# A change to a kernel

A Trainium2 kernel in raw Bass. Each change is traced through the code before it is run; then its result is given, and at the end why.

## The inputs

From the reference program:

~~~python
D_MODEL = 1024
BATCH = 1
SEQ = 1024
DEPTH = 2
DEC_BATCH = 8
DEC_SEQ = 8
PAST_LEN = 1024
PAGE_SIZE = 128
HEAD_DIM = 64
N_EVEN = (DEPTH + 1) // 2
N_ODD = DEPTH // 2
NSA_HEADS = 8
NSA_KV = 2
NSA_REP = NSA_HEADS // NSA_KV
CMP_STRIDE = 16
CMP_BLOCK = 2 * CMP_STRIDE
CMP_HIDDEN = 2 * HEAD_DIM
SEL_BLOCK = 64
N_SELECT = 16
WINDOW = 512
Q_BLOCK = 128
ROPE_DIM = HEAD_DIM // 4
ROPE_THETA = 500000.0
RWKV_HEADS = 8
RWKV_WIDTH = RWKV_HEADS * HEAD_DIM
LORA_W = 64
LORA_A = 64
LORA_G = 128
RWKV_GN_EPS = 64e-5
GLA_HEADS = 4
GLA_DK = D_MODEL // 2 // GLA_HEADS
GLA_DV = D_MODEL // GLA_HEADS
GLA_RANK = 16
GLA_TAU = 16.0
GLA_CHUNK = 64
D_FF = ((8 * D_MODEL // 3 + 255) // 256) * 256
NSA_Q = NSA_HEADS * HEAD_DIM
NSA_KVW = 3 * 2 * NSA_KV * HEAD_DIM
NSA_IN = NSA_Q + NSA_KVW + 3 * NSA_HEADS
RWKV_IN = 3 * RWKV_WIDTH + LORA_W + LORA_A + LORA_G
EVEN_IN = NSA_IN + RWKV_IN
MIX_WIDTH = NSA_Q + RWKV_WIDTH
GLA_KW = GLA_HEADS * GLA_DK
GLA_VW = GLA_HEADS * GLA_DV
~~~

The reference program's inputs, by name, type and shape:

~~~text
x_prompt: float32 [1, 1024, 1024]
x_sample: float32 [8, 8, 1024]
cache_nsa_kv: float32 [1, 80, 128, 4, 2, 64]
cache_nsa_win: float32 [1, 8, 512, 2, 2, 64]
state_rwkv: float32 [1, 8, 8, 64, 64]
state_rwkv_shift: float32 [1, 8, 1792]
state_gla: float32 [1, 8, 4, 128, 256]
page_table: int32 [8, 8]
norm_mix: float32 [2, 1024]
norm_ffn: float32 [2, 1024]
w_in_even: float32 [1, 1024, 3096]
nsa_qnorm: float32 [1, 64]
nsa_knorm: float32 [1, 3, 64]
cmp_w1: float32 [1, 2, 32, 64, 128]
cmp_w2: float32 [1, 2, 128, 64]
cmp_pe: float32 [1, 2, 32, 64]
rwkv_mu: float32 [1, 1792]
rwkv_w0: float32 [1, 512]
rwkv_wB: float32 [1, 64, 512]
rwkv_a0: float32 [1, 512]
rwkv_aB: float32 [1, 64, 512]
rwkv_gB: float32 [1, 128, 512]
rwkv_kk: float32 [1, 512]
rwkv_ka: float32 [1, 512]
rwkv_rk: float32 [1, 8, 64]
rwkv_ln_w: float32 [1, 512]
rwkv_ln_b: float32 [1, 512]
w_out_even: float32 [1, 1024, 1024]
w_in_odd: float32 [1, 1024, 3088]
gla_gate_up: float32 [1, 16, 512]
gla_gate_b: float32 [1, 512]
gla_norm: float32 [1, 256]
w_out_odd: float32 [1, 1024, 1024]
ffn_gate: float32 [2, 1024, 2816]
ffn_up: float32 [2, 1024, 2816]
ffn_down: float32 [2, 2816, 1024]
~~~

## The kernel

This version passes the check below. Parts that the changes do not touch are left out, as marked.

~~~python
from contextlib import ExitStack
import numpy as np
import concourse.bass as bass
from concourse import mybir
F32 = mybir.dt.float32
F32R = mybir.dt.float32r
I32 = mybir.dt.int32
BF16 = mybir.dt.bfloat16
ALU = mybir.AluOpType
ACT = mybir.ActivationFunctionType
AX = mybir.AxisListType.X
ds = bass.ds
P = 128
D = 1024
KT = D // P
NP = 1024
NB, SS = 8, 8
NS = NB * SS
TOK = NP + NS
HD = 64
# ... lines 21 to 24 left out
NCMP = 63
NSEL = 17
# ... lines 27 to 33 left out
def _constants():
# ... lines 35 to 61 left out
    half = 8
# ... lines 63 to 72 left out
class Signal:
    def __init__(self, nc, ctx, name):
        self.sem = ctx.enter_context(nc.semaphore(name))
# ... lines 76 to 84 left out
def allocate(nc, ctx):
    sb = lambda name, shape: ctx.enter_context(nc.sbuf_tensor(name, shape, F32))
    sem = lambda n: ctx.enter_context(nc.semaphore(n))
# ... lines 88 to 101 left out
    g.ps = ctx.enter_context(nc.psum_tensor("ps", [P, 8, 512], F32))
    return g
def allocate_mixer(g, ctx, shapes):
    sb = lambda name, shape: ctx.enter_context(g.nc.sbuf_tensor(name, shape, F32))
# ... lines 106 to 174 left out
def output_and_feed_forward(g, layer, act_in, waiting, first, w_out, gain, w_gate, w_up, w_down, const_size):
# ... lines 176 to 179 left out
    flat = lambda x: x.rearrange("p a n -> p (a n)")
    with ExitStack() as ctx:
        sb = lambda n, shape, dt=F32, on=ctx: on.enter_context(nc.sbuf_tensor(name + n, shape, dt))
# ... lines 183 to 203 left out
        def _(sp):
# ... lines 205 to 216 left out
            with sp.Fori(1, FT) as i:
                sp.wait_ge(s.gate_lo, i + F0)
                sp.dma_start(w[0][:, :, :], w_gate[ds(i, 1)].rearrange("a p k n -> (a p) k n")).then_inc(s.gate_here, 16)
                sp.wait_ge(s.up_lo, i + F0)
                sp.dma_start(w[1][:, :, :], w_up[ds(i, 1)].rearrange("a p k n -> (a p) k n")).then_inc(s.up_here, 16)
        @block.gpsimd
        def _(pool):
# ... lines 224 to 238 left out
            def add_squares(t):
                norm.squared.next(pool)
                if t >= 1:
                    pool.drain()
                    pool.tensor_tensor(sqsum, sqsum, sq, ALU.add).then_inc(norm.summed.sem, 1)
# ... lines 244 to 274 left out
        def _(pe):
            def sums(c):
                o, n = CH[c]
                pe.matmul(g.ps[:, 6 + c % 2, 0:n], g.mean[:, :], sqsum[:, o:o + n], start=True, stop=True).then_inc(norm.mean_ready.sem, 1)
            def gate(f, opening=False):
                pe.wait_ge(s.gate_lo, f + 1)
                pe.wait_ge(s.gate_out, f + 1)
                for k in range(KT):
# ... lines 283 to 285 left out
                    if opening and k == KT - 3:
                        pe.wait_ge(norm.summed.sem, (layer + 1) * (KT - 1))
# ... lines 288 to 338 left out
        def _(act):
# ... lines 340 to 353 left out
            def gained(t):
                act.wait_ge(so.out, T0 + t + 3)
                norm.rounded.mark(act.activation(fh[t][:, :], g.resid[:, t, :], ACT.Copy, scale=gain[:, t:t + 1]))
                if t >= 2:
                    act.wait_ge(norm.summed.sem, layer * (KT - 1) + t - 1)
# ... lines 359 to 408 left out
        def _(dve):
# ... lines 410 to 417 left out
            for t in range(KT):
                dve.wait_ge(so.done, T0 + t + 1)
                for c, (o, n) in enumerate(CH):
                    m = dve.tensor_tensor(g.resid[:, t, o:o + n], g.resid[:, t, o:o + n], g.ps[:, 3 * (t % 2) + c, 0:n], ALU.add)
# ... lines 422 to 429 left out
            for part, (f0, nf) in enumerate(PARTS):
                n0 = D0 + part * KT
                with dve.Fori(0, nf) as i:
# ... lines 433 to 445 left out
                    dve.tensor_copy(flat(hh[:, ds(i, 1), :]), prod[:, :])
                    dve.drain()
                    dve.tensor_tensor(flat(hl[:, ds(i, 1), :]), prod[:, :], flat(hh[:, ds(i, 1), :].bitcast(F32)), ALU.subtract)\
                       .then_inc(s.hid_ready, 1)
                    dve.drain()
                with dve.Fori(0, KT // 2) as i:
                    for t in range(2):
                        dve.wait_ge(s.down_done, 2 * i + n0 + t + 1)
                        for c, (o, n) in enumerate(CH):
                            r = flat(g.resid[:, ds(2 * i + t, 1), o:o + n])
                            m = dve.tensor_tensor(r, r, g.ps[:, 3 * t + c, 0:n], ALU.add)
                        m.then_inc(s.down_out, 1)
def nsa_project(g, d, rw):
# ... lines 459 to 465 left out
    with ExitStack() as ctx:
        sem = lambda s: ctx.enter_context(nc.semaphore("np_" + s))
        sb = lambda s, shape: ctx.enter_context(nc.sbuf_tensor("np_" + s, shape, F32))
# ... lines 469 to 477 left out
        product, squared, summed, root, scaled = sem("product"), sem("squared"), sem("summed"), sem("root"), sem("scaled")
# ... lines 479 to 482 left out
        def _(sp):
# ... lines 484 to 489 left out
            for t, R in tiles:
# ... lines 491 to 493 left out
                sp.dma_start(d.kv[t * P:t * P + R, 384:768], g.vtok[0:R, t, :]).then_inc(stored[t % 2], 16)
# ... lines 495 to 501 left out
        def _(pe):
# ... lines 503 to 526 left out
            def turn(t, R):
                pe.wait_ge(normed, t + 1)
                if t >= 1:
                    pe.wait_ge(moved, 2 * t)
                for j in range(7):
                    mm = pe.transpose(g.ps[:, 6 + j // 4, (j % 4) * P:(j % 4) * P + R], qk[t % 2][0:R, j * P:j * P + P],
                                      g.ident[0:R, 0:R])
                mm.then_inc(turned, 1)
# ... lines 535 to 538 left out
            for t, R in tiles:
                if t + 1 < 9:
                    project(*tiles[t + 1])
                turn(t, R)
        @block.scalar
        def _(act):
            def move(t, R):
                act.wait_ge(turned, t + 1)
                act.activation(g.qT[:, :, t * P:t * P + R], g.ps[:, 6, :].rearrange("p (a b) -> p a b", b=P)[:, :, 0:R], ACT.Copy, scale=0.125)\
# ... lines 548 to 552 left out
            for t, R in tiles:
                b = 3 * (t % 2)
                act.wait_ge(product, t + 1)
                if t >= 1:
                    act.wait_ge(summed, t)
                act.activation(sq[0:R, 0:512], g.ps[0:R, b, 0:512], ACT.Square)
                act.activation(sq[0:R, 512:QK], g.ps[0:R, b + 1, 0:384], ACT.Square).then_inc(squared, 1)
                act.activation(g.vtok[0:R, t, :], g.ps[0:R, b + 2, 0:384], ACT.Copy)
                act.activation(g.gates[0:R, t, :], g.ps[0:R, b + 2, 384:408], ACT.Copy).then_inc(freed_v, 1)
                act.wait_ge(summed, t + 1)
# ... lines 563 to 572 left out
        def _(dve):
            def move(t, R):
                dve.wait_ge(turned, t + 1)
                dve.tensor_copy(g.kT[:, :, t * P:t * P + R], g.ps[:, 7, 0:384].rearrange("p (a b) -> p a b", b=P)[:, :, 0:R])\
                   .then_inc(moved, 1)
            dve.wait_ge(rw_mean, 1)
            for p, o, n in rw_banks:
                dve.scalar_tensor_tensor(rw_y[:, o:o + n], p, -1.0 / HD, rw_y[:, o:o + n], ALU.mult, ALU.add)
# ... lines 581 to 587 left out
            dve.tensor_scalar(rw_y, rw_y, rw_col("lnw"), rw_col("lnb"), ALU.mult, ALU.add)
            dve.drain()
            dve.tensor_tensor(rw_y, rw_y, rw.bonus[1], ALU.add)
# ... lines 591 to 595 left out
            for t, R in tiles:
# ... lines 597 to 602 left out
                dve.tensor_reduce(rn[0:R, 1, :], sq[0:R, :].rearrange("p (h c) -> p h c", c=HD), AX, ALU.add).then_inc(summed, 1)
# ... lines 604 to 613 left out
                dve.tensor_tensor(v, v, rn[0:R, 0, :].unsqueeze(2).to_broadcast([R, H, HD]), ALU.mult).then_inc(scaled, 1)
                dve.drain()
                cos = g.rope[0:R, t, 0:8].unsqueeze(1).to_broadcast([R, H, 8])
                sin = g.rope[0:R, t, 8:16].unsqueeze(1).to_broadcast([R, H, 8])
# ... lines 618 to 623 left out
                dve.tensor_tensor(v[:, :, 8:16], rot[0:R, 2], rot[0:R, 3], ALU.add).then_inc(normed, 1)
# ... lines 625 to 628 left out
def nsa_compress(g, d):
    nc = g.nc
    with ExitStack() as ctx:
        sem = lambda s: ctx.enter_context(nc.semaphore("nc_" + s))
        sb = lambda s, shape: ctx.enter_context(nc.sbuf_tensor("nc_" + s, shape, F32))
        past = [sb(f"past{i}", [P, NB, 512]) for i in range(2)]
        rows = sb("rows", [P, 4, 4, P])
# ... lines 636 to 642 left out
        hid = sb("hid", [P, 2, NB + 2, NCMP])
        pt = ctx.enter_context(nc.sbuf_tensor("nc_pages", [1, NB * 8], I32))
        w_here, rows_here, pt_here = sem("w_here"), sem("rows_here"), sem("pt_here")
        past_here = [[sem(f"past_here{of}{i}") for i in range(2)] for of in range(2)]
# ... lines 647 to 650 left out
        def pages(eng, of):
            for s in range(4):
                if s >= 2:
                    eng.wait_ge(past_packed, 2 * (s - 2) + of + 1)
                for b in (2 * of, 2 * of + 1):
                    for i in range(8):
                        at = (4 * (s % 2) + b) * 8 + i
                        page = eng.value_load(pt[0:1, at:at + 1], min_val=0, max_val=79)
                        eng.dma_start(past[s % 2][:, 2 * b:2 * b + 2, i * 64:(i + 1) * 64],
                                      d.cache_cmp[ds(page, 1), :, 2 * (s // 2):2 * (s // 2) + 2, :].rearrange("a p g n -> (a p) g n"))\
                           .then_inc(past_here[of][s % 2], 16)
# ... lines 662 to 674 left out
        def _(pe):
# ... lines 676 to 681 left out
            for s in range(4):
                for i in range(4):
                    mm = pe.transpose(g.ps[:, s, i * P:(i + 1) * P], rows[:, i, s, :], g.ident)
                mm.then_inc(turned, 1)
            pe.wait_ge(moved, 4)
            def hidden(s):
# ... lines 688 to 691 left out
                for l in range(16):
                    w = w1[:, s // 2, l, :]
                    n0 = l // 8
                    mm = pe.matmul(g.ps[:, b, 0:504].rearrange("p (a n) -> p a n", n=NCMP), w, packed[s % 2][:, :, l % 8, n0:n0 + NCMP],
                                   start=(l == 0), stop=(l == 15))
                    if s % 2 == 0:
                        mm = pe.matmul(g.ps[:, b + 1, 0:2 * NCMP].rearrange("p (a n) -> p a n", n=NCMP), w, pairs[:, s:s + 2, l % 8, n0:n0 + NCMP],
                                       start=(l == 0), stop=(l == 15))
                mm.then_inc(h_done, 1)
            def compressed(s):
# ... lines 702 to 705 left out
                if s < 2:
                    for gr in range(2):
                        q = slice(64 * gr, 64 * gr + 64)
                        mm = pe.matmul(g.ps[q, 6, 0:252].rearrange("p (a n) -> p a n", n=NCMP), w2[:, 0, :], hid[:, s % 2, gr:8:2, :], start=True, stop=True)
                        if prompt:
                            mm = pe.matmul(g.ps[q, 7, 0:NCMP], w2[:, 0, :], hid[:, s % 2, 8 + gr, :], start=True, stop=True)
                else:
                    for b in range(10 if prompt else 8):
                        mm = pe.matmul(g.ps[0:NCMP, 4 + b // 8, 64 * (b % 8):64 * (b % 8) + 64], hid[:, s % 2, b, :], w2[:, 1, :],
# ... lines 715 to 724 left out
        def _(act):
            for s in range(4):
                for i in range(4):
                    src = d.kv[i * 256:(i + 1) * 256, :].rearrange("(p e) c -> p e c", e=2)
                    at = 384 * (s // 2) + 64 * (s % 2)
                    act.dma_start(rows[:, i, s, :].rearrange("p (e c) -> p e c", e=2), src[:, :, at:at + 64]).then_inc(rows_here, 16)
# ... lines 731 to 744 left out
        def _(dve):
            dve.memset(g.vc[:, 8, :, :], 0.0)
# ... lines 747 to 750 left out
            def pack(s):
                for of in range(2):
                    dve.wait_ge(past_here[of][s % 2], 16 * 16 * (s // 2 + 1))
                    if s >= 2:
                        dve.wait_ge(h_done, s - 1)
                    h = slice(4 * of, 4 * of + 4)
                    dve.tensor_copy(packed[s % 2][:, h, :, :], past[s % 2][:, h, :].rearrange("p a (n l) -> p a l n", l=8)).then_inc(past_packed, 1)
            pack(0)
            pack(1)
            for s in range(4):
# ... lines 761 to 763 left out
                half = slice(4 * (s % 2), 4 * (s % 2) + 4)
                if s < 2:
                    m = dve.tensor_copy(g.kcT[:, half, :], g.ps[:, 6, 0:252].rearrange("p (a n) -> p a n", n=NCMP))
                    if s == 0:
                        m = dve.tensor_copy(g.kcT[:, 8, :], g.ps[:, 7, 0:NCMP])
                else:
                    m = dve.tensor_copy(g.vc[0:NCMP, half, :, :], g.ps[0:NCMP, 4, :].rearrange("p (a x n) -> p a x n", x=2, n=HD))
                    if s == 2:
                        m = dve.tensor_copy(g.vc[0:NCMP, 8, :, :], g.ps[0:NCMP, 5, 0:P].rearrange("p (x n) -> p x n", n=HD))
                m.then_inc(c_out, 1)
def sample_buffers(g, ctx):
    nc = g.nc
    sb = lambda s, shape, dt=F32: ctx.enter_context(nc.sbuf_tensor("ns_" + s, shape, dt))
    g.past = [sb(f"past{i}", [P, 8, 2 * P]) for i in range(4)]
    g.win = [sb(f"win{i}", [P, 4, 2 * P]) for i in range(4)]
    g.pt = sb("pages", [1, NB * 8], I32)
    g.past_here = [ctx.enter_context(nc.semaphore(f"ns_past_here{i}")) for i in range(4)]
    g.newv = sb("newv", [SS, NB, 2 * P])
    g.gate = sb("gate", [P, 4, 3])
# ... lines 783 to 792 stand in the diff
    def keys(t, part):
        return list(range(t + 1)) if part == 0 else list(range(max(0, t - 4), t + 1))
    def size(y):
        t, r, part = pairs[y]
        return len(keys(t, part)) + part
    steps = [(y, a, min(4, 2 * size(y) - a)) for y in range(len(pairs)) for a in range(0, 2 * size(y), 4)]
    of_pair = [[x for x, s in enumerate(steps) if s[0] == y] for y in range(len(pairs))]
    with ExitStack() as ctx:
        sem = lambda s: ctx.enter_context(nc.semaphore("na_" + s))
        sb = lambda s, shape, dt=F32: ctx.enter_context(nc.sbuf_tensor("na_" + s, shape, dt))
        idle = g.resid[:, :, :].rearrange("p a n -> p (a n)")
        prob = [idle[:, 0:2048].rearrange("p (a n) -> p a n", n=1024), idle[:, 2048:3584].rearrange("p (a n) -> p a n", n=768)]
        probT = [idle[:, 3584:5632].rearrange("p (s n) -> p s n", n=P), idle[:, 5632:7168].rearrange("p (s n) -> p s n", n=P)]
        top = sb("top", [P, 4, 2])
        total = sb("total", [P, 4, 2])
        weight = sb("weight", [P, 4, 2])
        masks = sb("masks", [P, 3, P], BF16)
        cmpmask = sb("cmpmask", [P, 8, NCMP], BF16)
        scored, maxed, expd, scaled = sem("scored"), sem("maxed"), sem("expd"), sem("scaled")
        turned, moved = sem("turned"), sem("moved")
        masks_ready, blank, summed, stored = sem("masks_ready"), sem("blank"), sem("summed"), sem("stored")
        block = ctx.enter_context(nc.Block())
        ident, causal, window = (masks[:, x, :] for x in range(3))
        @block.sync
        def _(sp):
            sp.dma_start(g.pt[:, :], d.pages).then_inc(g.pt_here, 16)
            sp.wait_ge(g.pt_here, 16)
            for b in range(4):
                load_past(g, d, sp, b)
            sp.dma_start(g.newv[:, :, 0:2 * P], d.kv[NP:TOK, 512:768].rearrange("(b q) c -> q b c", q=SS)).then_inc(g.small_here, 16)
# ... lines 823 to 830 left out
            for b in range(4):
                sp.wait_ge(g.past_here[b], 9 * 16)
            sp.wait_ge(g.small_here, 65 * 16)
        @block.gpsimd
        def _(pool):
            for x in range(2):
                pool.memset(prob[1][:, x, 640 + NCMP:768], 0.0).then_inc(blank, 1)
        @block.tensor
        def _(pe):
            def scores(y):
                t, r, part = pairs[y]
                if y >= 1:
                    pe.wait_ge(expd, 2 * y)
                ks = keys(t, part)
                lo, n = ks[0] * P, len(ks) * P
                over = {len(ks) - 1: causal}
                if part == 1 and t >= 4:
                    over[0] = window
                f = [slice(64 * gr, 64 * gr + 64) for gr in range(2)]
                q = [g.qT[f[gr], r, t * P:t * P + P] for gr in range(2)]
                for a in range(0, n, 512):
                    m = min(512, n - a)
                    inside = [j for j in over if a <= j * P < a + m]
                    for gr in range(2):
                        mm = pe.matmul(g.ps[:, 2 * gr + a // 512, 0:m], q[gr], g.kT[f[gr], 1 + part, lo + a:lo + a + m], start=True, stop=not inside)
                for a in range(0, n, 512):
                    inside = [j for j in over if a <= j * P < a + min(512, n - a)]
                    for j in inside:
                        for gr in range(2):
                            mm = pe.matmul(g.ps[:, 2 * gr + a // 512, j * P - a:j * P - a + P], ident, over[j], start=False, stop=(j == inside[-1]))
                if part == 1:
                    out = [g.ps[:, 2 * gr + 1, 256:256 + NCMP] for gr in range(2)]
                    for gr in range(2):
                        pe.matmul(out[gr], q[gr], g.kcT[f[gr], 8, :], start=True, stop=False, skip_group_check=True)
                    for gr in range(2):
                        mm = pe.matmul(out[gr], ident, cmpmask[:, t, :], start=False, stop=True, skip_group_check=True)
                mm.then_inc(scored, 1)
            def turn(x):
                y, a, n = steps[x]
                t, r, part = pairs[y]
                m = size(y)
                pe.wait_ge(scaled, 2 * y + (a + n - 1) // m + 1)
                if x >= 2:
                    pe.wait_ge(moved, x - 1)
                for j in range(a, a + n):
                    gr, s = divmod(j, m)
                    at = 640 if part == 1 and s == m - 1 else s * P
                    mm = pe.transpose(g.ps[:, 4 + x % 2, (j - a) * P:(j - a) * P + P], prob[part][:, gr, at:at + P], g.ident)
                mm.then_inc(turned, 1)
            def values(y):
# ... lines 881 to 885 left out
                for s in range(n):
                    for gr in range(2):
                        if part == 1 and s == n - 1:
                            v = g.vc[:, 8, gr, :]
                        else:
                            v = g.vtok[:, keys(t, part)[s], (1 + part) * P + 64 * gr:(1 + part) * P + 64 * gr + 64]
                        mm = pe.matmul(g.ps[64 * gr:64 * gr + 64, 6 + t % 2, r * P:r * P + P], v, probT[part][:, gr * n + s, :],
                                       start=(part == 0 and s == 0), stop=(part == 1 and s == n - 1))
                mm.then_inc(summed, 1)
            pe.wait_ge(masks_ready, 1)
            scores(0)
            for y in range(len(pairs)):
                if y + 1 < len(pairs):
                    scores(y + 1)
                xs = of_pair[y]
                for x in xs[0:2]:
                    turn(x)
                if y >= 1:
                    values(y - 1)
                for x in xs[2:]:
                    turn(x)
            values(len(pairs) - 1)
        @block.scalar
        def _(act):
            def exponent(y, gr):
# ... lines 911 to 914 left out
                act.wait_ge(maxed, i + 1)
                if y >= 2:
                    act.wait_ge(turned, of_pair[y - 2][-1] + 1)
                x = prob[part][:, gr, :]
                s = g.ps[:, b:b + 2, :].rearrange("p a n -> p (a n)")[:, 0:n]
                a = act.activation(x[:, 0:n], s, ACT.Exp, bias=top[:, i % 4, 0:1], accum_out=total[:, i % 4, 0:1])
                if part == 1:
                    a = act.activation(x[:, 640:640 + NCMP], g.ps[:, b + 1, 256:256 + NCMP], ACT.Exp, bias=top[:, i % 4, 1:2],
                                       accum_out=total[:, i % 4, 1:2])
                a.then_inc(expd, 1)
            def move(x):
# ... lines 926 to 928 left out
                if y >= 2:
                    act.wait_ge(summed, y - 1)
                act.activation(probT[part][:, a:a + n, :], g.ps[:, 4 + x % 2, 0:n * P].rearrange("p (a b) -> p a b", b=P), ACT.Copy)\
# ... lines 932 to 945 left out
        def _(dve):
            def maxima(y, gr):
# ... lines 948 to 951 left out
                dve.wait_ge(scored, y + 1)
                if y >= 2:
                    dve.wait_ge(expd, i - 3)
                s = g.ps[:, b:b + 2, :].rearrange("p a n -> p (a n)")[:, 0:n]
                m = dve.tensor_reduce(top[:, i % 4, 0:1], s, AX, ALU.max, negate=True)
                if part == 1:
                    m = dve.tensor_reduce(top[:, i % 4, 1:2], g.ps[:, b + 1, 256:256 + NCMP], AX, ALU.max, negate=True)
                m.then_inc(maxed, 1)
            def weights(y, gr):
                t, r, part = pairs[y]
                i = 2 * y + gr
                dve.wait_ge(expd, i + 1)
                gate = lambda c: g.gates[:, t, 3 * (4 * gr + r) + c:3 * (4 * gr + r) + c + 1]
                n = len(keys(t, part)) * P
                dve.reciprocal(weight[:, i % 4, 0:1 + part], total[:, i % 4, 0:1 + part])
                dve.drain()
                x = prob[part][:, gr, :]
                m = dve.tensor_scalar(x[:, 0:n], x[:, 0:n], weight[:, i % 4, 0:1], gate(1 + part), ALU.mult, ALU.mult)
                if part == 1:
                    c = x[:, 640:640 + NCMP]
                    m = dve.tensor_scalar(c, c, weight[:, i % 4, 1:2], gate(0), ALU.mult, ALU.mult)
                m.then_inc(scaled, 1)
            def store(t):
                dve.wait_ge(summed, 8 * t + 8)
# ... lines 976 to 980 left out
            dve.tensor_copy(ident, g.ident)
            dve.tensor_copy(causal, g.causal)
            dve.tensor_copy(window, g.window)
            dve.tensor_copy(cmpmask[:, :, :], g.cmpmask).then_inc(masks_ready, 1)
            seen = g.gates[:, 0, :].rearrange("p (h c) -> p h c", c=3)[:, :, 0:1]
            dve.tensor_scalar(seen, seen, g.seen, None, ALU.mult)
            dve.drain()
            maxima(0, 0)
            maxima(0, 1)
            for y in range(len(pairs)):
                for gr in range(2):
                    weights(y, gr)
                if y % 8 == 1 and y > 8:
                    store(y // 8 - 1)
                if y + 1 < len(pairs):
                    for gr in range(2):
                        maxima(y + 1, gr)
            store(7)
def nsa_sample(g, d):
    nc = g.nc
# ... lines 1001 to 1011 stand in the diff
        imp = sb("imp", [P, 4, NSEL])
        least = sb("least", [P, 2])
# ... lines 1014 to 1029 stand in the diff
        def _(pe):
            def combos(i):
# ... lines 1032 to 1064 stand in the diff
                        mm = pe.transpose(g.ps[:, 4 + a // 4, (a % 4) * P:(a % 4) * P + P], prob[:, a * P:a * P + P], g.ident)
                    else:
                        c = 1536 + 8 * (a - 12)
                        mm = pe.transpose(g.ps[0:8, 7, (a - 12) * P:(a - 12) * P + P], prob[:, c:c + 8], g.ident)
# ... lines 1069 to 1094 stand in the diff
                act.activation(prob[:, 0:1024], g.ps[:, 0:2, :].rearrange("p a n -> p (a n)"), ACT.Exp, bias=top[:, 0:1])
                act.activation(prob[:, 1024:1536], g.ps[:, 2, :], ACT.Exp, bias=top[:, 1:2])
                act.activation(prob[:, 1536:1544], g.ps[:, 3, 0:8], ACT.Exp, bias=top[:, 0:1])
# ... lines 1098 to 1130 stand in the diff
                dve.scalar_tensor_tensor(imp[:, 2, 1:15], imp[:, 1, 1:15], least[:, 0:1], g.blkid[:, 1:15], ALU.is_equal, ALU.mult)
                dve.drain()
                dve.tensor_reduce(least[:, 1:2], imp[:, 2, 1:15], AX, ALU.max)
# ... lines 1134 to 1154 stand in the diff
                dve.tensor_copy(probT[:, 0:12, :], g.ps[:, 4:7, :].rearrange("p a (b n) -> p (a b) n", n=P))
                dve.wait_ge(turned, 2 * i + 2)
# ... lines 1157 to 1162 stand in the diff
                dve.drain()
# ... lines 1164 to 1169 stand in the diff
                        h = 4 * gr + r
                        src = g.ps[0:64, 7, 256:256 + P].rearrange("p (b s) -> p b s", b=2)[:, :, 8 * h:8 * h + 8]
# ... lines 1172 to 1177 stand in the diff
    g.kT = sb("kT", [P, KSETS, TOK])
    g.vtok = sb("vtok", [P, 9, KSETS * P])
    g.gates = sb("gates", [P, 9, 24])
    g.kcT = sb("kcT", [P, 9, NCMP])
    g.vc = sb("vc", [P, 9, 2, HD])
RWKV_GROUPS = [(0, 4), (4, 4), (8, 4), (12, 4), (16, 1)]
def rwkv_mix(g, d, late):
    nc = g.nc
    with ExitStack() as ctx:
        sb = lambda s, shape: ctx.enter_context(nc.sbuf_tensor("rw_" + s, shape, F32))
        kept = lambda s, shape: late.enter_context(nc.sbuf_tensor("rw_" + s, shape, F32, side="right"))
        two = lambda s, shape: [sb(f"{s}{i}", shape) for i in range(2)]
        idle = g.resid[:, :, :]
        ar0 = sb("ar", [P, 17, 2, 64])
        b = names(
            w=[sb("w0", [P, KT, P]), sb("w1", [P, KT, P])],
            lora=kept("lora", [P, 2, TOK]),
            lw=kept("lw", [P, 2, 512]),
# ... lines 1196 to 1217 left out
        h = signals(nc, ctx, "rh_", "scored masked tokens powers wg_ready wg_out u_ready u_out y_ready y_out s_ready s_out m8_s "
                    "lowered mixed squared rooted logged summed decayed factored spared bonus_in centered scaled shifted")
        w_here = [ctx.enter_context(nc.semaphore("rw_w_here0")), ctx.enter_context(nc.semaphore("rw_w_here1"))]
        small, st_here, stored, y_stored = (ctx.enter_context(nc.semaphore("rw_" + n)) for n in ("small", "st_here", "stored", "y_stored"))
# ... lines 1222 to 1229 left out
def rwkv_mixed(dve, g, b, i, x, out):
    x8 = x[:, NP:TOK].rearrange("p (b q) -> p b q", q=SS)
    o8 = out[:, NP:TOK].rearrange("p (b q) -> p b q", q=SS)
    dve.tensor_scalar(out[:, 0:1], x[:, 0:1], -1.0, None, ALU.mult)
    dve.tensor_tensor(o8[:, :, 1:8], x8[:, :, 0:7], x8[:, :, 1:8], ALU.subtract)
    dve.tensor_tensor(o8[:, :, 0:1], b.shift[:, i, :].unsqueeze(2), x8[:, :, 0:1], ALU.subtract)
    dve.tensor_copy(b.last[:, i, 0:8].unsqueeze(2), x8[:, :, 7:8])
    dve.tensor_copy(b.last[:, i, 8:9], x[:, NP - 1:NP])
def rwkv_features(g, d, b, s, w_here, small):
    nc = g.nc
    tiles = range(5)
    with nc.Block() as block:
# ... lines 1242 to 1281 left out
        def _(dve):
            for n, i in enumerate(tiles):
# ... lines 1284 to 1288 left out
                dve.tensor_tensor(out[:, 1:NP], x[:, 0:NP - 1], x[:, 1:NP], ALU.subtract)
                rwkv_mixed(dve, g, b, i, x, out)
                dve.drain()
                s.mixed_in.mark(dve.scalar_tensor_tensor(out, out, g.col["mu"][:, i:i + 1], x, ALU.mult, ALU.add))
def rwkv_prepare(g, d, b, s, st_here):
# ... lines 1294 to 1297 left out
    with nc.Block() as block:
# ... lines 1299 to 1335 left out
        def _(dve):
# ... lines 1337 to 1344 left out
            dve.tensor_tensor_scan(b.cum[:, :], g.scan, b.lw_[:, :], 0.0, ALU.mult, ALU.add)
# ... lines 1346 to 1351 left out
            dve.scalar_tensor_tensor(b.k[:, :], b.raw[0], 1.0, b.k[:, :], ALU.add, ALU.mult)
# ... lines 1353 to 1372 left out
            dve.tensor_copy(b.endp[0][:, 0:16].unsqueeze(2), chunked(b.e[:, 0:NP])[:, :, 63:64])
            dve.tensor_copy(b.endp[0][:, 16:24].unsqueeze(2), b.e[:, NP:TOK].rearrange("p (b q) -> p b q", q=SS)[:, :, 7:8])
            dve.memset(b.st[0][:, :], 0.0)
def rwkv_heads(g, d, b, s, w_here, st_here, stored, y_stored, filled, taken):
    nc = g.nc
    halves = [slice(0, 64), slice(64, P)]
# ... lines 1379 to 1399 left out
    mixed, squared, rooted, logged, summed, decayed = s.mixed, s.squared, s.rooted, s.logged, s.summed, s.decayed
# ... lines 1401 to 1421 left out
    with nc.Block() as block:
# ... lines 1423 to 1452 left out
        def _(pe):
            def scores(j, i):
                c0, n = RWKV_GROUPS[i]
                ar, bt, kt, v = b.ar[j % 2], b.bt[j % 2], b.kt[j % 2], b.v[j % 2]
                if i == 0 and j >= 1:
                    mixed.next(pe, 3)
                for c in range(n):
                    t = slice(64 * (c0 + c), 64 * (c0 + c) + 64)
                    art = ar[:, c0 + c, :, :].rearrange("p a t -> p (a t)")
                    for x, left in enumerate((bt, kt)):
                        for h in halves:
                            o = 256 * (c % 2) + P * x
                            pe.matmul(g.ps[h, c // 2, o:o + P], left[h, t], art[h, :], start=True, stop=True)
                    for h in halves:
                        pe.matmul(g.ps[h, 6, 64 * c:64 * c + 64], art[h, 0:64], bt[h, t], start=True, stop=True)
                for q in reversed(range(0, n, 2)):
                    m = min(2, n - q)
                    t = slice(64 * (c0 + q), 64 * (c0 + q + m))
                    if m == 2:
                        both = ar[:, c0 + q:c0 + q + 2, :, :].rearrange("p c a t -> p (c a t)")[:, 64:192]
                        pe.transpose(g.ps[:, 3 + q, 0:P], both, g.ident)
                    pe.transpose(g.ps[0:64, 3 + q, 0:P], ar[:, c0 + q, 0, :], g.ident)
                    for x, src in enumerate((bt, kt, v)):
                        mm = pe.transpose(g.ps[0:64 * m, 3 + q, P * x + P:P * x + 2 * P], src[:, t], g.ident)
                s.scored.mark(mm)
# ... lines 1478 to 1580 left out
            def decay(j, name, of):
                h = slice(0, 64) if "z" in name else slice(64, P)
# ... lines 1583 to 1848 left out
        def _(dve):
# ... lines 1850 to 1863 left out
            def inverse(j, i, level):
# ... lines 1865 to 1880 left out
                if i == 4:
                    dve.drain()
                    eight = lambda x: x.unsqueeze(1).to_broadcast([P, NB, 64])
                    rows = g.brow.unsqueeze(2).to_broadcast([P, NB, 64])
# ... lines 1885 to 1909 left out
            def mix(j, what, step):
                n = 3 * j + "krv".index(what)
                tile = RWKV_USES[5 + n]
                x, out = b.raw[n % 2], (b.k[:, :], b.r[:, :], b.v[(j + 1) % 2])["krv".index(what)]
                if step == 0:
                    for c in range(3):
                        consumed(dve, j, f"{what}{c}")
                    dve.tensor_tensor(out[:, 1:NP], x[:, 0:NP - 1], x[:, 1:NP], ALU.subtract)
                if step == 1:
                    rwkv_mixed(dve, g, b, tile, x, out)
                if step == 2:
                    dve.drain()
                    mixed.mark(dve.scalar_tensor_tensor(out, out, g.col["mu"][:, tile:tile + 1], x, ALU.mult, ALU.add))
# ... lines 1923 to 2038 left out
def gla_mix(g, d):
    nc = g.nc
    with ExitStack() as ctx:
        sb = lambda s, shape: ctx.enter_context(nc.sbuf_tensor("gl_" + s, shape, F32))
        two = lambda s, shape: [sb(f"{s}{i}", shape) for i in range(2)]
        sem = lambda s: ctx.enter_context(nc.semaphore("gl_" + s))
# ... lines 2045 to 2064 left out
def gla_heads(g, d, b, s, signal, here, small, v_here, st_here, st_stored, st8_stored, o_stored):
    nc = g.nc
    soft, shifted, exped, keys, rooted, scaled = signal.soft, signal.shifted, signal.exped, signal.keys, signal.rooted, signal.scaled
    outer, o_ready, o_out, state, kt8_ready, qe8_ready = signal.outer, signal.o_ready, signal.o_out, signal.state, signal.kt8_ready, signal.qe8_ready
# ... lines 2069 to 2096 left out
    rows = lambda t: P if t < 8 else NS
    with nc.Block() as block:
# ... lines 2099 to 2152 left out
        def _(pe):
# ... lines 2154 to 2205 left out
            for h in phases:
                n, q = h + 1, h - 1
                for x in sequence(h):
# ... lines 2209 to 2239 left out
                    if kind == "V":
# ... lines 2241 to 2243 left out
                        R = rows(t)
# ... lines 2245 to 2252 left out
                    if kind == "F":
# ... lines 2254 to 2256 left out
                        R = rows(t)
# ... lines 2258 to 2262 left out
        def _(act):
            def took(a):
                a.then_inc(s.taken_a, 1)
            def out(h, t):
                act.drain()
                o_ready.next(act)
                R = rows(t)
# ... lines 2270 to 2329 left out
        def _(dve):
# ... lines 2331 to 2410 left out
            for h in phases:
                n, q = h + 1, h - 1
                for x in sequence(h):
# ... lines 2414 to 2433 left out
                    if kind == "F":
                        R = rows(t)
# ... lines 2436 to 2475 left out
def pack(inp):
# ... lines 2477 to 2500 left out
    win = inp["cache_nsa_win"][0].reshape(NB, 4, P, 2, P)
# ... lines 2502 to 2527 left out
def kernel(**inputs):
# ... lines 2529 to 2541 left out
    rows, win = kv[:, 0:2].reshape(TOK, 4, 2, HD), kv[:, 2]
# ... lines 2543 to 2552 left out
~~~

## The check

Each version is built for the chip and then run in the instruction-level simulator with its race detector on. The run must end, and the outputs must be finite and agree with the reference within bounds. A version can fail by a data race, a semaphore race, a deadlock, NaN or inf, wrong values, a read of memory that it has not written, or a refusal by the build. The simulator fills memory that was never written with NaN and refuses most reads of bytes that still belong to an earlier tile.

## Change 1, to the kernel above

~~~diff
--- before.py
+++ after.py
@@ -783,10 +783,17 @@
     g.small_here, g.gates_out = (ctx.enter_context(nc.semaphore("ns_" + n)) for n in ("small_here", "gates_out"))
     g.pt_here = ctx.enter_context(nc.semaphore("ns_pt_here"))
 def load_past(g, d, sp, b):
+    past, win = cached_rows(g, b)
     for i in range(8):
         page = sp.value_load(g.pt[0:1, b * 8 + i:b * 8 + i + 1], min_val=0, max_val=79)
-        sp.dma_start(g.past[b % 4][:, i, :], d.cache_slc[ds(page, 1), :, :].rearrange("a p n -> (a p) n")).then_inc(g.past_here[b % 4], 16)
-    sp.dma_start(g.win[b % 4][:, :, :], d.cache_win[b]).then_inc(g.past_here[b % 4], 16)
+        sp.dma_start(past[:, i, :], d.cache_slc[ds(page, 1), :, :].rearrange("a p n -> (a p) n")).then_inc(g.past_here[b % 4], 16)
+    sp.dma_start(win, d.cache_win[b]).then_inc(g.past_here[b % 4], 16)
+def cached_rows(g, b):
+    if b in (4, 5):
+        flat = (g.vtok[:, :, :] if b == 4 else g.qT[:, :, :]).rearrange("p a n -> p (a n)")
+        return flat[:, 0:2048].rearrange("p (a n) -> p a n", n=2 * P), flat[:, 2048:3072].rearrange("p (a n) -> p a n", n=2 * P)
+    i = b if b < 4 else b - 6
+    return g.past[i][:, :, :], g.win[i][:, :, :]
 def nsa_prompt(g, d):
     nc = g.nc
     pairs = [(t, r, part) for t in range(8) for r in range(4) for part in range(2)]
@@ -1001,11 +1008,12 @@
     with ExitStack() as ctx:
         sem = lambda s: ctx.enter_context(nc.semaphore("ns_" + s))
         sb = lambda s, shape: ctx.enter_context(nc.sbuf_tensor("ns_" + s, shape, F32))
-        past, win, past_here = g.past, g.win, g.past_here
+        past, win = ([cached_rows(g, b)[x] for b in range(NB)] for x in range(2))
+        past_here = g.past_here
         newv, gate = g.newv, g.gate
         qs = sb("qs", [P, NB, 32])
         prob = sb("prob", [P, 1536 + 80])
-        probT = sb("probT", [P, 15, P])
+        probT = sb("probT", [P, 16, P])
         top = sb("top", [P, 3])
         total = sb("total", [P, 3])
         weight = sb("weight", [P, 3])
@@ -1014,16 +1022,20 @@
         o = sb("o", [P, HD])
         oT = sb("oT", [HD, P])
         queries = sem("queries")
-        scored, maxed, cmp_exp, cmp_norm, cmp_turned, cmp_moved = (sem(s) for s in
-            ("scored", "maxed", "cmp_exp", "cmp_norm", "cmp_turned", "cmp_moved"))
+        small_scored, win_scored, past_scored = sem("small_scored"), sem("win_scored"), sem("past_scored")
+        cmp_maxed, cmp_exp, cmp_norm, cmp_turned, cmp_moved = (sem(s) for s in
+            ("cmp_maxed", "cmp_exp", "cmp_norm", "cmp_turned", "cmp_moved"))
         imp_row, imp_moved, imp_sum, dropped, expd = (sem(s) for s in ("imp_row", "imp_moved", "imp_sum", "dropped", "expd"))
         turned, moved, summed, mixed, o_turned, o_out = (sem(s) for s in ("turned", "moved", "summed", "mixed", "o_turned", "o_out"))
         block = ctx.enter_context(nc.Block())
         @block.sync
         def _(sp):
+            load_past(g, d, sp, 4)
+            sp.wait_ge(queries, 1)
+            load_past(g, d, sp, 5)
             sp.dma_start(g.resid[:, :, :], d.x).then_inc(g.tokens_moved, 16)
-            for b in range(4, NB):
-                sp.wait_ge(summed, b // 2 - 1)
+            sp.wait_ge(summed, 1)
+            for b in (6, 7):
                 load_past(g, d, sp, b)
             sp.wait_ge(g.tokens_moved, 80)
         @block.tensor
@@ -1032,33 +1044,36 @@
                 for j in range(4):
                     b, gr = 2 * i + j // 2, j % 2
                     yield j, b, gr, qs[64 * gr:64 * gr + 64, b, :]
-            pe.wait_ge(queries, 1)
-            for i in range(4):
-                four = [(slice(32 * j, 32 * j + 32), slice(64 * gr, 64 * gr + 64), b, q) for j, b, gr, q in combos(i)]
+            def four(i):
+                return [(slice(32 * j, 32 * j + 32), slice(64 * gr, 64 * gr + 64), b, q) for j, b, gr, q in combos(i)]
+            def scores(i):
+                for rows, f, b, q in four(i):
+                    pe.matmul(g.ps[rows, 3, 16:16 + NCMP], q, g.kcT[f, b, :], start=True, stop=True, skip_group_check=True)
+                for x in range(1, 3):
+                    for rows, f, b, q in four(i):
+                        mm = pe.matmul(g.ps[rows, 3, 8 * x - 8:8 * x], q, g.kT[f, x, NP + 8 * b:NP + 8 * b + 8], start=True, stop=True,
+                                       skip_group_check=True)
+                mm.then_inc(small_scored, 1)
                 for b in (2 * i, 2 * i + 1):
                     pe.wait_ge(past_here[b % 4], 9 * 16 * (i // 2 + 1))
-                if i >= 1:
-                    pe.wait_ge(expd, i)
-                for rows, f, b, q in four:
-                    pe.matmul(g.ps[rows, 3, 16:16 + NCMP], q, g.kcT[f, b, :], start=True, stop=True, skip_group_check=True)
-                for x in range(1, 3):
-                    for rows, f, b, q in four:
-                        pe.matmul(g.ps[rows, 3, 8 * x - 8:8 * x], q, g.kT[f, x, NP + 8 * b:NP + 8 * b + 8], start=True, stop=True, skip_group_check=True)
-                for rows, f, b, q in four:
-                    pe.matmul(g.ps[rows, 2, :].rearrange("p (a n) -> p a n", n=P), q, win[b % 4][f, :, 0:P], start=True, stop=True)
+                for rows, f, b, q in four(i):
+                    mm = pe.matmul(g.ps[rows, 2, :].rearrange("p (a n) -> p a n", n=P), q, win[b][f, :, 0:P], start=True, stop=True)
+                mm.then_inc(win_scored, 1)
                 for half in range(2):
-                    for rows, f, b, q in four:
-                        mm = pe.matmul(g.ps[rows, half, :].rearrange("p (a n) -> p a n", n=P), q, past[b % 4][f, 4 * half:4 * half + 4, 0:P],
+                    for rows, f, b, q in four(i):
+                        mm = pe.matmul(g.ps[rows, half, :].rearrange("p (a n) -> p a n", n=P), q, past[b][f, 4 * half:4 * half + 4, 0:P],
                                        start=True, stop=True)
-                mm.then_inc(scored, 1)
+                    mm.then_inc(past_scored, 1)
+            def turn_compressed(i):
                 pe.wait_ge(cmp_norm, i + 1)
-                if i >= 1:
-                    pe.wait_ge(o_out, i)
-                pe.transpose(g.ps[0:NCMP, 4, 0:P], prob[:, 1536 + 16:1536 + 16 + NCMP], g.ident).then_inc(cmp_turned, 1)
+                pe.transpose(g.ps[0:NCMP, 3, 256:256 + P], prob[:, 1536 + 16:1536 + 16 + NCMP], g.ident).then_inc(cmp_turned, 1)
+            def importance(i):
                 pe.wait_ge(cmp_moved, i + 1)
-                pe.matmul(g.ps[:, 5, 0:NSEL], probT[0:NCMP, 14, :], g.selmap[0:NCMP, :], start=True, stop=True).then_inc(imp_row, 1)
+                pe.matmul(g.ps[:, 3, 128:128 + NSEL], probT[0:NCMP, 14 + i % 2, :], g.selmap[0:NCMP, :], start=True, stop=True,
+                          skip_group_check=True).then_inc(imp_row, 1)
                 pe.wait_ge(imp_moved, i + 1)
-                pe.matmul(g.ps[:, 5, 64:64 + NSEL], g.samerow, imp[:, 0, :], start=True, stop=True, skip_group_check=True).then_inc(imp_sum, 1)
+                pe.matmul(g.ps[:, 3, 192:192 + NSEL], g.samerow, imp[:, 0, :], start=True, stop=True, skip_group_check=True).then_inc(imp_sum, 1)
+            def turn(i):
                 pe.wait_ge(expd, i + 1)
                 for a in range(14):
                     if a < 12:
@@ -1069,26 +1084,46 @@
                     if a == 11:
                         mm.then_inc(turned, 1)
                 mm.then_inc(turned, 1)
+            def values_past(i):
                 pe.wait_ge(moved, i + 1)
                 for a in range(8):
-                    for rows, f, b, q in four:
-                        pe.matmul(g.ps[rows, 4, 0:64], probT[:, a, rows], past[b % 4][:, a, P + f.start:P + f.stop], start=(a == 0), stop=False)
-                for rows, f, b, q in four:
+                    for rows, f, b, q in four(i):
+                        pe.matmul(g.ps[rows, 4, 0:64], probT[:, a, rows], past[b][:, a, P + f.start:P + f.stop], start=(a == 0), stop=False)
+                for rows, f, b, q in four(i):
                     pe.matmul(g.ps[rows, 4, 0:64], probT[0:8, 12, rows], newv[:, b, f], start=False, stop=True)
+            def values_rest(i):
                 for a in range(4):
-                    for rows, f, b, q in four:
-                        pe.matmul(g.ps[rows, 5, 0:64], probT[:, 8 + a, rows], win[b % 4][:, a, P + f.start:P + f.stop], start=(a == 0), stop=False)
-                for rows, f, b, q in four:
+                    for rows, f, b, q in four(i):
+                        pe.matmul(g.ps[rows, 5, 0:64], probT[:, 8 + a, rows], win[b][:, a, P + f.start:P + f.stop], start=(a == 0), stop=False)
+                for rows, f, b, q in four(i):
                     pe.matmul(g.ps[rows, 5, 0:64], probT[0:8, 13, rows], newv[:, b, P + f.start:P + f.stop], start=False, stop=True)
-                for rows, f, b, q in four:
-                    mm = pe.matmul(g.ps[rows, 6, 0:64], probT[0:NCMP, 14, rows], g.vc[0:NCMP, b, f.start // 64, :], start=True, stop=True)
+                for rows, f, b, q in four(i):
+                    mm = pe.matmul(g.ps[rows, 6, 0:64], probT[0:NCMP, 14 + i % 2, rows], g.vc[0:NCMP, b, f.start // 64, :], start=True, stop=True)
                 mm.then_inc(summed, 1)
+            def turn_output(i):
                 pe.wait_ge(mixed, i + 1)
+                if i >= 1:
+                    pe.wait_ge(o_out, i)
                 pe.transpose(g.ps[0:64, 7, 256:256 + P], o[:, :], g.ident).then_inc(o_turned, 1)
+            pe.wait_ge(queries, 1)
+            scores(0)
+            turn_compressed(0)
+            importance(0)
+            for i in range(4):
+                if i >= 1:
+                    turn_output(i - 1)
+                turn(i)
+                if i + 1 < 4:
+                    scores(i + 1)
+                    turn_compressed(i + 1)
+                    importance(i + 1)
+                values_past(i)
+                values_rest(i)
+            turn_output(3)
         @block.scalar
         def _(act):
             for i in range(4):
-                act.wait_ge(maxed, i + 1)
+                act.wait_ge(cmp_maxed, i + 1)
                 act.activation(prob[:, 1552:1552 + NCMP], g.ps[:, 3, 16:16 + NCMP], ACT.Exp, bias=top[:, 2:3],
                                accum_out=total[:, 2:3]).then_inc(cmp_exp, 1)
                 act.wait_ge(dropped, i + 1)
@@ -1098,33 +1133,41 @@
                 act.activation(prob[:, 1544:1552], g.ps[:, 3, 8:16], ACT.Exp, bias=top[:, 1:2]).then_inc(expd, 1)
         @block.vector
         def _(dve):
-            part = sb("part", [P, 4])
+            part = sb("part", [P, 7])
+            blocks = sb("blocks", [P, 16])
             dve.tensor_copy(qs[:, :, :].rearrange("p b (r q) -> p b r q", q=8),
                             g.qT[:, :, NP:TOK].rearrange("p r (b q) -> p b r q", q=8)).then_inc(queries, 1)
-            for i in range(4):
-                dve.wait_ge(scored, i + 1)
+            def largest(i):
+                dve.wait_ge(small_scored, i + 1)
+                dve.tensor_reduce(top[:, 2:3], g.ps[:, 3, 16:16 + NCMP], AX, ALU.max)
                 dve.tensor_tensor(g.ps[:, 3, 0:8], g.ps[:, 3, 0:8], g.smask, ALU.add)
                 dve.tensor_tensor(g.ps[:, 3, 8:16], g.ps[:, 3, 8:16], g.smask, ALU.add)
+                dve.drain()
+                dve.tensor_scalar(top[:, 2:3], top[:, 2:3], -1.0, None, ALU.mult)
+                dve.tensor_reduce(part[:, 1:3], g.ps[:, 3, 0:16].rearrange("p (a n) -> p a n", n=8), AX, ALU.max).then_inc(cmp_maxed, 1)
+                dve.wait_ge(win_scored, i + 1)
                 dve.tensor_tensor(g.ps[:, 2, 0:8], g.ps[:, 2, 0:8], g.swmask, ALU.add)
-                dve.tensor_reduce(top[:, 2:3], g.ps[:, 3, 16:16 + NCMP], AX, ALU.max)
-                dve.drain()
-                dve.tensor_reduce(part[:, 0:1], g.ps[:, 2, :], AX, ALU.max)
-                dve.tensor_reduce(part[:, 1:2], g.ps[:, 3, 8:16], AX, ALU.max)
-                dve.drain()
-                dve.tensor_tensor(top[:, 1:2], part[:, 0:1], part[:, 1:2], ALU.max)
-                dve.drain()
-                dve.tensor_scalar(top[:, 1:3], top[:, 1:3], -1.0, None, ALU.mult).then_inc(maxed, 1)
                 dve.wait_ge(cmp_exp, i + 1)
                 dve.reciprocal(weight[:, 2:3], total[:, 2:3])
                 dve.drain()
                 c = prob[:, 1552:1552 + NCMP]
                 dve.tensor_scalar(c, c, weight[:, 2:3], None, ALU.mult).then_inc(cmp_norm, 1)
+                dve.tensor_reduce(part[:, 0:1], g.ps[:, 2, :], AX, ALU.max)
+                dve.drain()
+                dve.tensor_tensor(top[:, 1:2], part[:, 0:1], part[:, 2:3], ALU.max)
+                dve.wait_ge(past_scored, 2 * i + 1)
+                dve.tensor_reduce(blocks[:, 0:8], g.ps[:, 0, :].rearrange("p (m n) -> p m n", n=64), AX, ALU.max)
+                dve.drain()
+                dve.tensor_scalar(top[:, 1:2], top[:, 1:2], -1.0, None, ALU.mult)
+                dve.wait_ge(past_scored, 2 * i + 2)
+                dve.tensor_reduce(blocks[:, 8:16], g.ps[:, 1, :].rearrange("p (m n) -> p m n", n=64), AX, ALU.max)
+            def choose(i):
                 dve.wait_ge(cmp_turned, i + 1)
-                dve.tensor_copy(probT[0:NCMP, 14, :], g.ps[0:NCMP, 4, 0:P]).then_inc(cmp_moved, 1)
+                dve.tensor_copy(probT[0:NCMP, 14 + i % 2, :], g.ps[0:NCMP, 3, 256:256 + P]).then_inc(cmp_moved, 1)
                 dve.wait_ge(imp_row, i + 1)
-                dve.tensor_copy(imp[:, 0, :], g.ps[:, 5, 0:NSEL]).then_inc(imp_moved, 1)
+                dve.tensor_copy(imp[:, 0, :], g.ps[:, 3, 128:128 + NSEL]).then_inc(imp_moved, 1)
                 dve.wait_ge(imp_sum, i + 1)
-                dve.tensor_copy(imp[:, 1, :], g.ps[:, 5, 64:64 + NSEL])
+                dve.tensor_copy(imp[:, 1, :], g.ps[:, 3, 192:192 + NSEL])
                 dve.drain()
                 dve.tensor_reduce(least[:, 0:1], imp[:, 1, 1:15], AX, ALU.min)
                 dve.drain()
@@ -1134,21 +1177,22 @@
                 dve.drain()
                 dve.tensor_scalar(imp[:, 3, 0:16], g.blkid[:, 0:16], least[:, 1:2], NEG, ALU.is_equal, ALU.mult)
                 dve.drain()
+                dve.tensor_tensor(blocks[:, :], blocks[:, :], imp[:, 3, 0:16], ALU.add)
+                dve.drain()
+                dve.tensor_reduce(part[:, 0:1], blocks[:, :], AX, ALU.max)
+                dve.drain()
+                dve.tensor_tensor(top[:, 0:1], part[:, 0:1], part[:, 1:2], ALU.max)
+                dve.drain()
+                dve.tensor_scalar(top[:, 0:1], top[:, 0:1], -1.0, None, ALU.mult)
                 s = g.ps[:, 0:2, :].rearrange("p a (m n) -> p (a m) n", n=64)
-                dve.tensor_tensor(s, s, imp[:, 3, 0:16].unsqueeze(2).to_broadcast([P, 16, 64]), ALU.add)
-                dve.drain()
-                dve.tensor_reduce(part[:, 0:1], g.ps[:, 0:2, :].rearrange("p a n -> p (a n)"), AX, ALU.max)
-                dve.tensor_reduce(part[:, 1:2], g.ps[:, 3, 0:8], AX, ALU.max)
-                dve.drain()
-                dve.tensor_tensor(top[:, 0:1], part[:, 0:1], part[:, 1:2], ALU.max)
-                dve.drain()
-                dve.tensor_scalar(top[:, 0:1], top[:, 0:1], -1.0, None, ALU.mult).then_inc(dropped, 1)
+                dve.tensor_tensor(s, s, imp[:, 3, 0:16].unsqueeze(2).to_broadcast([P, 16, 64]), ALU.add).then_inc(dropped, 1)
+            def sums(i):
                 dve.wait_ge(expd, i + 1)
-                dve.tensor_reduce(part[:, 0:1], prob[:, 0:1024], AX, ALU.add)
-                dve.tensor_reduce(part[:, 1:2], prob[:, 1024:1536], AX, ALU.add)
-                dve.tensor_reduce(part[:, 2:4], prob[:, 1536:1552].rearrange("p (a b) -> p a b", b=8), AX, ALU.add)
-                dve.drain()
-                dve.tensor_tensor(total[:, 0:2], part[:, 0:2], part[:, 2:4], ALU.add)
+                dve.tensor_reduce(part[:, 3:4], prob[:, 0:1024], AX, ALU.add)
+                dve.tensor_reduce(part[:, 4:5], prob[:, 1024:1536], AX, ALU.add)
+                dve.tensor_reduce(part[:, 5:7], prob[:, 1536:1552].rearrange("p (a b) -> p a b", b=8), AX, ALU.add)
+                dve.drain()
+                dve.tensor_tensor(total[:, 0:2], part[:, 3:5], part[:, 5:7], ALU.add)
                 dve.drain()
                 dve.reciprocal(weight[:, 0:2], total[:, 0:2])
                 dve.wait_ge(turned, 2 * i + 1)
@@ -1157,6 +1201,7 @@
                 dve.tensor_copy(probT[0:8, 12:14, :], g.ps[0:8, 7, 0:256].rearrange("p (b n) -> p b n", n=P)).then_inc(moved, 1)
                 dve.drain()
                 dve.tensor_tensor(weight[:, 0:2], weight[:, 0:2], gate[:, i, 1:3], ALU.mult)
+            def mix(i):
                 dve.wait_ge(summed, i + 1)
                 dve.drain()
                 dve.tensor_scalar(o[:, :], g.ps[:, 4, 0:64], weight[:, 0:1], None, ALU.mult)
@@ -1164,6 +1209,7 @@
                 dve.scalar_tensor_tensor(o[:, :], g.ps[:, 5, 0:64], weight[:, 1:2], o[:, :], ALU.mult, ALU.add)
                 dve.drain()
                 dve.scalar_tensor_tensor(o[:, :], g.ps[:, 6, 0:64], gate[:, i, 0:1], o[:, :], ALU.mult, ALU.add).then_inc(mixed, 1)
+            def put(i):
                 dve.wait_ge(o_turned, i + 1)
                 for gr in range(2):
                     for r in range(4):
@@ -1172,6 +1218,19 @@
                         dst = g.act[64 * (h % 2):64 * (h % 2) + 64, h // 2, NP + 16 * i:NP + 16 * i + 16].rearrange("p (b s) -> p b s", b=2)
                         m = dve.tensor_copy(dst, src)
                 m.then_inc(o_out, 1)
+            largest(0)
+            choose(0)
+            for i in range(4):
+                if i >= 1:
+                    mix(i - 1)
+                sums(i)
+                if i >= 1:
+                    put(i - 1)
+                if i + 1 < 4:
+                    largest(i + 1)
+                    choose(i + 1)
+            mix(3)
+            put(3)
 def nsa_layer_buffers(g, ctx):
     sb = lambda name, shape: ctx.enter_context(g.nc.sbuf_tensor(name, shape, F32))
     g.qT = sb("qT", [P, 4, TOK])
~~~

### Trace

1. Hunks in order.
 - `load_past` and the new `cached_rows` place b=4 in `g.vtok`, b=5 in `g.qT`, b=6,7 in `g.past[0..1]` and `g.win[0..1]`. The semaphores stay `past_here[b % 4]`.
 - `nsa_sample` buffers: `past` and `win` are lists indexed by b, and `probT` grows from 15 to 16 slots.
 - Semaphores: `scored` and `maxed` become `small_scored`, `win_scored`, `past_scored`, `cmp_maxed`.
 - SP: load 4 at once, load 5 after `queries`, loads 6 and 7 after `summed` 1.
 - PE: split into functions and pipelined. The compressed transpose and the importance rows move from banks 4 and 5 to bank 3, columns 256, 128 and 192.
 - ACT: its first wait is renamed.
 - DVE: `part` has 7 columns, `blocks` is new, and the loop is split into `largest`, `choose`, `sums`, `mix`, `put`.

2. Shapes of the borrowed memory. `vtok` is [P, 9, KSETS*P]. A 384-column store `g.vtok[0:R, t, :]` fixes KSETS*P at 384, so a row holds 3456 values. `qT` holds 4*1088 = 4352. The use is 2048 + 1024 = 3072, so both fit. The views are [P,8,256] and [P,4,256], the same shapes as `g.past` and `g.win`, so `past[b][f, 4*half:4*half+4, 0:P]` and `win[b][:, a, ...]` keep their meaning.

3. Is anything in `vtok` or `qT` still needed? `vtok` is read by PE in the prompt block, which ends before this block. The old code already relied on that block end, since it loaded `g.resid`, the prompt's `prob`, first thing here. No printed sample line reads `vtok`; values come from `newv`, `past`, `win`, `vc`. `qT[:, :, NP:TOK]` lies partly inside 0:3072 (1024:1088 and 2112:2176), and its only reader is the copy to `qs`, which increments `queries`. SP waits `queries` 1 before load 5. That closes it. The waits on the `vtok` stores in `nsa_project` are left out, though `newv` is loaded from that same `d.kv` afterwards.

4. Loads 6 and 7 overwrite past and win 0 and 1. Their readers are `scores(0)`, `values_past(0)` and `values_rest(0)`. `summed` sits on the last matmul of `values_rest(0)`, and the Trainium skill (TensorE page) says matmuls complete in program order, so `summed` 1 covers all of them.

5. Counts on `past_here`. The prompt leaves each at 144 and waits for it. Load 4 takes [0] to 288, 5 takes [1], 6 takes [2], 7 takes [3]. PE waits 144 for i=0,1 and 288 for i=2,3. Could PE's wait for 144 on [0] be met by load 4's increments? Load 4 is issued only after 144 has already been reached, so the wait rests on the old nine alone. The wait for 288 needs all eighteen.

6. PE and DVE order, first trip. PE: small scores to bank 3, `small_scored` 1; bank 2, `win_scored` 1; bank 0, `past_scored` 1; bank 1, `past_scored` 2; then it waits `cmp_norm` 1. DVE: bank 3 reduce, two mask adds, drain, negate `top[:, 2:3]`, reduce to `part[:, 1:3]` with `cmp_maxed`. ACT exponentiates bank 3 columns 16:79. DVE adds to bank 2 only, then waits `cmp_exp`, so it is not in bank 3 with ACT. `cmp_norm` follows both, so the transpose into bank 3 meets nobody. DVE reads bank 0 while PE writes bank 1, and bank 1 only after count 2.

7. Does the transpose or importance matmul in bank 3 destroy columns 0:16, which ACT reads later? `start=True` clears bits, not data, as the PSUM page of the Trainium skill says, and the columns 0:16, 16:79, 128:145, 192:209, 256:384 are disjoint. Each is a one-matmul group, so no accumulation depends on the bits. DVE's copies in `choose` alternate with PE through `cmp_moved`, `imp_row`, `imp_moved`, `imp_sum`; ACT is held at `dropped`.

8. Next use of bank 3: `scores(1)` runs after `turn(0)`, which waited `expd` 1, placed on ACT's last read (bank 3, 8:16). DVE's accesses to banks 0 to 3 precede `dropped` 1. So banks 0 to 3 are free, for i=1 and likewise for 2 and 3.

9. Banks 4 to 6. `turn(0)` writes them, `sums(0)` copies them, and `values_past(0)` waits `moved` 1, which comes after both copies. `mix(0)` reads after `summed` 1. `turn(1)` overwrites after `turn_output(0)` waited `mixed` 1. That holds in each trip.

10. Bank 7 is the delicate one: `put(0)` reads 256:384 and `turn(1)` writes 0:256 right after `turn_output(0)`. DVE runs `mix(0)`, `sums(1)`, `put(0)`. `sums(1)` waits `turned` 4, after both bank 7 transposes, so `put(0)` finds PE past bank 7. The next PE write there is `turn_output(1)`, which waits `o_out` 1. At i=3, `turn(3)` follows `turn_output(2)`, which waited `o_out` 2, and `put(2)` comes after `turned` 8. `turn_output(3)` waits `o_out` 3. No overlap.

11. SBUF reuse.
 - `probT[0:12]`: `sums(1)` writes after `mix(0)` waited `summed` 1.
 - Compressed slot: `choose(2)` writes slot 14, last read by `values_rest(0)`; `mix(0)` saw `summed` 1 earlier. `choose(1)` uses slot 15 while slot 14 is still needed, which is what the 16th slot serves.
 - `prob[:, 0:1552]`: ACT writes trip i+1 after `dropped`, and DVE passed `turned` 2i+2 before that. The compressed part is guarded by `cmp_turned` in `choose(i)`.
 - `o`: `mix(1)` comes after `put(0)`, which waited `o_turned` 1.
 - `weight[:, 0:2]`: `sums(i)` writes, `mix(i)` reads after a drain, `sums(i+1)` rewrites later.
 - `top`: rewritten in `largest(i+1)` after `sums(i)` waited `expd`.

12. Arithmetic and drains in `largest` and `choose`. `part[:, 1]` is the maximum of columns 0:8 and `part[:, 2]` of 8:16. `top[:, 1]` = max(window, part 2), then a drain, then the negation. Bank 2's mask add is separated from its reduce by a drain. `blocks` holds 16 maxima of 64 keys; adding `imp[:, 3, 0:16]`, constant over a block, before the final maximum equals masking first. `part[:, 1]` survives until `top[:, 0]`, because the only writes to `part` in between go to column 0. A drain stands between each producer and its reader here, including before `blocks + imp`. The large add carries `dropped` and follows the `top` write in order.

13. Deadlock, by trip. DVE before `mix(0)`: largest 0, choose 0, sums 0, largest 1, choose 1. PE supplies turn 0, scores 1, compressed 1, importance 1 before needing `moved` 1, then gives `summed` 1. `turn_output(0)` needs `mixed` 1; `turn(1)` needs `expd` 2 from `dropped` 2, already issued. `scores(2)` needs loads 4 and 5, which do not wait for PE. `scores(3)` needs loads 6 and 7, held only by `summed` 1. The end, `turn_output(3)`, needs `mixed` 4 and `o_out` 3, both ahead of it; `put(3)` follows.

14. Build. Operands stay legal: DVE takes at most one PSUM tensor input, and no output crosses a bank. The growth is 512 + 64 + 12 bytes per partition and two more semaphores; the total cannot be formed, since the allocations are partly left out.

15. Forecast: every suspicion closed. The riskiest new access is `put(i - 1)` reading bank 7 beside `turn(i)`, closed by the wait on `turned` 2i+2 in `sums` and `pe.wait_ge(o_out, i)`. The next is load 5 over `qT`, closed by `sp.wait_ge(queries, 1)`. What remains is unseen space and the group check. A pass is expected.

Verdict before the run: it passes the check (chance of passing: 87 in 100).

### Result

The version passed the check. It also gave the right result on a Trainium2 chip.

## Why change 1 passed

A near version failed with a data race:

~~~text
RaceCondition: Single-core race (core 0)
READ(ns_top) without proper synchronization with prior op WRITE(ns_top) which is DVE instruction #1513, but this READ is only synchronized with DVE instructions through #1512.
Prior Instruction I-16235 : DVE TensorTensor out=[dt.float32@ns_top_set+1:[[3, 128], [1, 1]]] in=[dt.float32@ns_part_set:[[7, 128], [1, 1]], dt.float32@ns_part_set+2:[[7, 128], [1, 1]]] op=AluOpType.max 
[cut]
~~~

From that version to this one:

~~~diff
--- before.py
+++ after.py
@@ -1158,4 +1158,5 @@
                 dve.wait_ge(past_scored, 2 * i + 1)
                 dve.tensor_reduce(blocks[:, 0:8], g.ps[:, 0, :].rearrange("p (m n) -> p m n", n=64), AX, ALU.max)
+                dve.drain()
                 dve.tensor_scalar(top[:, 1:2], top[:, 1:2], -1.0, None, ALU.mult)
                 dve.wait_ge(past_scored, 2 * i + 2)
~~~

The place of the fault is in `largest`. `dve.tensor_tensor(top[:, 1:2], part[:, 0:1], part[:, 2:3], ALU.max)` writes a value that `dve.tensor_scalar(top[:, 1:2], top[:, 1:2], -1.0, None, ALU.mult)` then reads on the same engine. Between them stand a wait on `past_scored`, which PE increments, the reduce into `blocks[:, 0:8]`, and a `dve.drain()`. Only the drain orders the pair.

The near version lacks exactly that drain. Its message names the prior write, a `max` into `ns_top_set+1` from `ns_part_set` and `ns_part_set+2`, as DVE #1513, with the read synchronized only through #1512. The cut message does not print the reader, but the one added line makes it likely the negation.

The rule comes from the message: a same-engine read needs its producer covered, and here neither the wait on PE's `past_scored` nor the unrelated reduce in between covers it. The VectorE page also says that its DRAIN does not make such a read safe. It differs in reporting that one intervening DVE op removed the stale read as measured on trn2, and the near version has one. So the near version's harm on the chip is unclear, and no chip run of it is shown.

The other new orders, such as bank 7 through `turned` and `o_out`, and load 5 through `queries`, hold by their printed waits.

The trace in hindsight. The forecast was right. Step 12 decided the near version's point: "then a drain, then the negation". Step 15 ranked `put(i - 1)` and load 5 as riskiest and passed over this drain.

Step 14 is false in "no output crosses a bank": `s = g.ps[:, 0:2, :]` is the output of the mask add and covers banks 0 and 1, as it did in the passing kernel before. Its sums recount correctly: 512 + 64 + 12 bytes, two more semaphores.

Step 3 left the `vtok` store waits open step 14 the space total, and step 15 the group check; the passing run settles these for this version.

To carry over. When a VectorE chain is split and unrelated work or waits on other engines are placed inside it, check that each small value, such as a running maximum, still has a drain, or a wait that covers its write, between its write and its read.
